# A change to a kernel

A Trainium2 kernel in raw Bass. Each change is traced through the code before it is run; then its result is given, and at the end why.

## The inputs

From the reference program:

~~~python
D_MODEL = 1024
BATCH = 1
SEQ = 128
DEPTH = 2
DEC_BATCH = 1
DEC_SEQ = 512
PAST_LEN = 256
GRID_W = 64
HEAD_DIM = 64
A_HEADS = 8
A_KV_HEADS = 2
B_HEADS = 8
C_HEADS = 16
A_WIDTH = A_HEADS * HEAD_DIM
A_KV_WIDTH = A_KV_HEADS * HEAD_DIM
B_WIDTH = B_HEADS * HEAD_DIM
C_WIDTH = C_HEADS * HEAD_DIM
DECAY_LORA = 64
ICLR_LORA = 64
GATE_LORA = 128
B_SHIFT_WIDTH = 3 * B_WIDTH + 2 * DECAY_LORA + 2 * ICLR_LORA + GATE_LORA
EVEN_IN = A_WIDTH + 2 * A_KV_WIDTH + B_SHIFT_WIDTH
EVEN_SPLITS = (A_WIDTH, A_WIDTH + A_KV_WIDTH, A_WIDTH + 2 * A_KV_WIDTH)
B_SPLITS = (B_WIDTH, 2 * B_WIDTH, 3 * B_WIDTH, 3 * B_WIDTH + DECAY_LORA, 3 * B_WIDTH + 2 * DECAY_LORA,
            3 * B_WIDTH + 2 * DECAY_LORA + ICLR_LORA, 3 * B_WIDTH + 2 * DECAY_LORA + 2 * ICLR_LORA)
NA_ROWS = 8
NA_COLS = 16
D_FF = 2816
N_EXPERTS = 8
TOP_K = 2
D_EXPERT = 1408
N_EVEN = (DEPTH + 1) // 2
N_ODD = DEPTH // 2
Q_BLOCK = 128
ROPE_THETA = 10000.0
EPS = 1e-6
GN_EPS = 64e-5
NEG_INF = -1e30
~~~

The reference program's inputs, by name, type and shape:

~~~text
x_prompt: float32 [1, 128, 1024]
x_sample: float32 [1, 512, 1024]
cache_a_k: float32 [1, 1, 256, 2, 64]
cache_a_v: float32 [1, 1, 256, 2, 64]
state_b_fwd: float32 [1, 1, 8, 64, 64]
state_b_bwd: float32 [1, 1, 8, 64, 64]
cache_c_k: float32 [1, 1, 256, 16, 64]
cache_c_v: float32 [1, 1, 256, 16, 64]
c: float32 [1, 1024]
c_ctx: float32 [1024]
ada_w: float32 [2, 1024, 6144]
ada_b: float32 [2, 6144]
norm1_g: float32 [2, 1024]
norm2_g: float32 [2, 1024]
final_norm_g: float32 [1024]
w_in_e: float32 [1, 1024, 2688]
w_out_e: float32 [1, 1024, 1024]
a_q_gain: float32 [1, 64]
a_k_gain: float32 [1, 64]
b_mu: float32 [1, 1920]
b_w0: float32 [1, 2, 512]
b_w2: float32 [1, 2, 64, 512]
b_a0: float32 [1, 2, 512]
b_a2: float32 [1, 2, 64, 512]
b_g2: float32 [1, 128, 512]
b_kk: float32 [1, 512]
b_ka: float32 [1, 512]
b_rk: float32 [1, 8, 64]
b_ln_g: float32 [1, 512]
b_ln_b: float32 [1, 512]
ffn_w_gu: float32 [1, 1024, 5632]
ffn_w_dn: float32 [1, 2816, 1024]
w_in_o: float32 [1, 1024, 3072]
w_out_o: float32 [1, 1024, 1024]
c_rpb: float32 [1, 16, 15, 31]
router_w: float32 [1, 1024, 8]
router_b: float32 [1, 8]
moe_w_gu: float32 [1, 8, 1024, 2816]
moe_w_dn: float32 [1, 8, 1408, 1024]
~~~

## The kernel

This version passes the check below. Parts that the changes do not touch are left out, as marked.

~~~python
from contextlib import ExitStack
import numpy as np
import concourse.bass as bass
from concourse import mybir
ALU = mybir.AluOpType
ACT = mybir.ActivationFunctionType
AX = mybir.AxisListType
F32 = mybir.dt.float32
F32R = mybir.dt.float32r
I32 = mybir.dt.int32
U32 = mybir.dt.uint32
P = 128
D = 1024
NT = 5
T = NT * P
J = D // P
HD = 64
# ... lines 18 to 24 left out
ZT = ZB // P
# ... lines 26 to 39 left out
ECH = 352
class Signal:
    def __init__(self, nc, ctx, name):
        self.sem = ctx.enter_context(nc.semaphore(name))
        self.base = 0
    def at(self, n):
        return self.base + n
class Kit:
    def __init__(self, nc, ctx, I, O):
        self.nc, self.ctx, self.I, self.O = nc, ctx, I, O
        self.signals, self.buffers, self.retired = {}, 0, []
    def sig(self, name, own=False):
        if name not in self.signals:
            self.signals[name] = self.retired.pop() if self.retired and not own else Signal(self.nc, self.ctx, name)
        return self.signals[name]
# ... lines 55 to 60 left out
    def sb(self, ctx, name, shape, dt=F32):
        return ctx.enter_context(self.nc.sbuf_tensor(self.unique(name), shape, dt))
    def ps(self, ctx, name, shape, dt=F32):
        return ctx.enter_context(self.nc.psum_tensor(self.unique(name), shape, dt))
# ... lines 65 to 74 left out
    def __init__(self, K, ctx, chunks, units, width, sources, hi, lo, parts=1):
        self.parts = parts
        self.K, self.chunks, self.units, self.width = K, chunks, units, width
# ... lines 78 to 96 left out
        for cols, src in self.sources(c, k):
# ... lines 98 to 136 left out
        for s, sig in enumerate(self.landed):
# ... lines 138 to 143 left out
    def each_unit(self, eng, step, behind={}):
        def chunk(c, first=False):
# ... lines 146 to 149 left out
        chunk(0, first=True)
# ... lines 151 to 184 left out
class Modulation:
    CH, HJ, LAYER = 512, J // 2, 6 * D // 512
    def __init__(self, K, ctx, first, pairs, ring, banks):
        self.K, self.first, self.pairs, self.ring, self.banks = K, first, pairs, ring, banks
        self.w = K.sb(ctx, "ada_w", [P, ring, self.HJ * self.CH])
        self.bias = K.sb(ctx, "ada_bias", [P, pairs, self.CH])
# ... lines 191 to 218 left out
        at = (l * self.LAYER + k) * self.CH
# ... lines 220 to 257 left out
    nc, I = K.nc, K.I
# ... lines 259 to 299 left out
    def __init__(self, K, ctx, layer, which, bank, store=None):
        self.K, self.layer, self.which, self.bank, self.store = K, layer, which, bank, store
# ... lines 302 to 311 left out
        self.turned, self.hi, self.lo = K.sig("norm_turned"), K.sig("norm_hi"), K.sig("norm_lo")
        self.stored = K.sig("norm_stored")
    def load(self, sp):
        K, l = self.K, self.layer
# ... lines 316 to 332 left out
        K = self.K
# ... lines 334 to 395 left out
    def __init__(self, K, rows, blocks, first, bank, flip=None):
        self.K, self.rows, self.blocks, self.first, self.bank, self.flip = K, rows, blocks, first, bank, flip
# ... lines 398 to 467 left out
def output_stage(K, layer, gate_row, w, rows, units, turn=None, hi=None, lo=None):
# ... lines 469 to 522 left out
        bank = K.ps(ctx, "norm_bank", [P, 2, 512])
# ... lines 524 to 542 left out
def ffn_stage(K):
    HALF, NB = 256, D_FF // P
# ... lines 545 to 611 left out
        W = T + 3
# ... lines 613 to 615 left out
        bank = K.ps(ctx, "shift_bank", [P, 2, 1024])
# ... lines 617 to 679 left out
class Attention:
    PIECES = ((0, 4, 0), (0, 5, 4), (1, 4, 0), (1, 7, 4))
    def __init__(self, K, ctx, heads, items, biased, bias_ready=None, flip=None):
        self.bias_ready, self.flip = bias_ready, flip
        self.K, self.heads, self.items, self.biased = K, heads, items, biased
# ... lines 685 to 687 left out
        self.bank = K.ps(ctx, "att_pieces", [P, 512])
        self.q = K.sb(ctx, "q_stack", [P, 2, NT * P], F32R)
        self.k = K.sb(ctx, "k_stack", [P, 2, 2, (NT + 2) * P], F32R)
        self.rows = [K.sb(ctx, f"rows_doubled{r}", [P, (to - first) * P]) for r, (_, to, first) in enumerate(self.PIECES)]
# ... lines 692 to 703 left out
    def piece_pe(self, pe, h, r):
        n = len(self.PIECES) * h + r
        which, to, first = self.PIECES[r]
# ... lines 707 to 709 left out
        for b in range(first, to):
            rows = self.rows[r][:, (b - first) * P:(b - first + 1) * P]
# ... lines 712 to 717 left out
    def double(self, pool, h, r):
        n = len(self.PIECES) * h + r
        which, to, first = self.PIECES[r]
        if h:
            pool.wait_ge(self.pieced.sem, self.pieced.at(n - len(self.PIECES) + 1))
        tiles, at = to - first, 0
        for src, m in self.heads[h]["qk"[which]]:
# ... lines 725 to 734 left out
    def piece_act(self, a, h, r):
        n = len(self.PIECES) * h + r
        which, to, first = self.PIECES[r]
        cols, w = slice(first * P, to * P), (to - first) * P
# ... lines 739 to 741 left out
    def piece_dve(self, dve, h, r):
        n = len(self.PIECES) * h + r
        which, to, first = self.PIECES[r]
        cols, w = slice(first * P, to * P), (to - first) * P
# ... lines 746 to 795 left out
    def exps(self, a):
        n = len(self.items)
        self.first_head(a, self.piece_act)
        for i in range(n + 2):
# ... lines 800 to 808 left out
            if i < n:
# ... lines 810 to 813 left out
                src = self.sb if self.biased else self.s
# ... lines 815 to 839 left out
                        dve.wait_ge(self.bias_ready.sem, self.bias_ready.at(it["head"] + 1))
                        dve.tensor_tensor(sb[:, 0:512], s[:, 0:512], it["bias"], ALU.add).then_inc(self.biasd.sem, 1)
# ... lines 842 to 858 left out
def even_attention_stage(K, z):
    I, O = K.I, K.O
# ... lines 861 to 967 left out
def attention_block(K, at, sync=None, gpsimd=None):
# ... lines 969 to 1004 left out
def odd_attention_stage(K, z, flip):
    I, O = K.I, K.O
    DR = 14
    with ExitStack() as ctx:
# ... lines 1009 to 1057 left out
        with ExitStack() as att:
            NB = 2
            bias = K.sb(att, "bias", [P, NB, DR, HD])
# ... lines 1061 to 1063 left out
            for h in range(C_HEADS):
                cols = slice(h * HD, (h + 1) * HD)
                vcols = slice(2 * D + h * HD, 2 * D + (h + 1) * HD)
                heads.append({"q": [(z[:, :, cols], NT)], "k": [(z[:, :, D + h * HD:D + (h + 1) * HD], NT), (kc[:, :, cols], 2)]})
                for t in range(NT):
                    it = {"values": [z[:, 0, vcols]], "out": z[:, t, cols], "head": h, "bias": None}
                    if t:
                        first = 6 - 2 * (t - 1)
                        it.update(values=[z[:, u, vcols] for u in range(1, NT)] + [vc[:, u, cols] for u in range(2)],
                                  bias=bias[:, h % NB, first:first + 8, :].rearrange("p r c -> p (r c)"))
                    items.append(it)
            at = Attention(K, att, heads, items, biased=True, bias_ready=s_masked, flip=flip)
            def load_bias(sp):
                sp.dma_start(outside[:], I["const_outside"]).then_inc(loaded.sem, 16)
                for h in range(C_HEADS):
                    if h >= NB:
                        sp.wait_ge(at.biasd.sem, at.biasd.at(2 * NT * (h - NB + 1)))
                    for r in range(2):
                        src = bass.AP(tensor=K.rpb_rows.tensor, offset=K.rpb_rows.offset + (h * 15 + 1 - r) * P,
                                      ap=[[1, HD], [P, DR], [1, HD]])
                        sp.dma_start(bias[r * HD:(r + 1) * HD, h % NB], src).then_inc(landed[h % NB].sem, 16)
            def mask_bias(pool, h):
# ... lines 1086 to 1089 left out
                out = outside[:].rearrange("p (o c) -> p o c", o=1).broadcast_to([P, DR, HD])
                pool.tensor_tensor(b, b, out, ALU.add).then_inc(s_masked.sem, 1)
            attention_block(K, at, load_bias, mask_bias)
            loaded.base += 16
            s_masked.base += C_HEADS
            for s in landed:
                s.base += 32 * (C_HEADS // NB)
def rwkv_stage(K, zs):
# ... lines 1098 to 1104 stand in the diff
    with ExitStack() as ctx:
        V = K.sb(ctx, "v_rows", [P, NT, CT * P])
        Y = K.sb(ctx, "y_chan", [P, CT, T])
        mask = K.sb(ctx, "masks", [P, 2, 2 * P])
        ST = K.sb(ctx, "state", [P, 2, CT, HD])
        SZ = K.sb(ctx, "state_zero", [P, HD])
        w2 = K.sb(ctx, "w2", [P, 2, CT * P])
        vec = K.sb(ctx, "channel_vectors", [P, 12, CT])
        KKG, KA, RK, LG, LB, W0, A0, OMKA, KEPS, GEPS = 0, 1, 2, 3, 4, 5, 7, 9, 10, 11
        ones2 = K.sb(ctx, "head_ones", [P, P])
        loaded = K.sig("loaded")
        s_turned, s_copied, s_spill = K.sig("qk_turned"), K.sig("qk_copied"), K.sig("x_moved")
        with ExitStack() as first:
            sin = K.sb(first, "state_in", [HD, 2, B_HEADS, HD])
            bank = K.ps(first, "rwkv_bank", [P, 2, 512])
            with nc.Block() as block:
                @block.sync
                def _(sp):
# ... lines 1123 to 1125 left out
                    for n, (w, d) in enumerate((("b_w2", 0), ("b_w2", 1), ("b_a2", 0), ("b_a2", 1))):
                        sp.dma_start(w2[HD * d:HD * d + HD, n // 2], I[w][0, d]).then_inc(loaded.sem, 16)
                    sp.dma_start(mask[:], I["const_masks"]).then_inc(loaded.sem, 16)
                    sp.dma_start(ones2[:], I["const_head_ones"]).then_inc(loaded.sem, 16)
# ... lines 1130 to 1151 left out
                def _(a):
                    a.activation(zs[:, WD, :], zs[:, WD, :], ACT.Tanh)
                    for t in range(NT):
                        a.wait_ge(s_turned.sem, s_turned.at(t + 1))
                        a.activation(V[:, t, :], bank[:, t % 2, :], ACT.Copy).then_inc(s_copied.sem, 1)
                    for d in range(2):
                        n = NT + d
                        a.wait_ge(s_turned.sem, s_turned.at(n + 1))
                        a.activation(ST[:, d], bank[:, n % 2, 0:CT * HD].rearrange("p (c i) -> p c i", c=CT), ACT.Copy).then_inc(s_copied.sem, 1)
# ... lines 1161 to 1172 left out
        with ExitStack() as scan:
            xf = K.x[:].rearrange("p t d -> p (t d)")
            ZR = [[K.sb(scan, f"zr{d}", [P, NT, 2, P]) for d in range(2)],
                  [xf[:, 2 * T * d:2 * T * (d + 1)].rearrange("p (c a n) -> p c a n", c=NT, a=2) for d in range(2)]]
            Kt = [[K.sb(scan, f"kt{d}", [P, T])[:] for d in range(2)], [xf[:, (4 + d) * T:(5 + d) * T] for d in range(2)]]
            Bt = [[K.sb(scan, f"bt{d}", [P, T])[:] for d in range(2)], [xf[:, (6 + d) * T:(7 + d) * T] for d in range(2)]]
            em = [[K.sb(scan, f"em{par}{d}", [P, NT]) for d in range(2)] for par in range(2)]
            half_end = K.sb(scan, "half_end", [P, NT])
# ... lines 1181 to 1194 stand in the diff
                K.sig("rw_" + n) for n in names)
# ... lines 1196 to 1202 stand in the diff
                return ap[:, c * P:(c + 1) * P]
            def z_r(ct, d, c):
                return ZR[ct % 2][d][:, c]
            def chunks(ap):
# ... lines 1207 to 1254 stand in the diff
                    pool.wait_ge(s_sig.sem, s_sig.at(8 * ct + 4 * d + 2))
                    pool.tensor_scalar(lw[:], lw[:], -DECAY, None, ALU.mult).then_inc(s_lw.sem, 1)
                return f
            def scan_dve(d):
                def f(dve, ct):
                    n = 2 * ct + d
                    dve.wait_ge(s_lw.sem, s_lw.at(n + 1))
                    for c in range(NT):
                        dve.tensor_tensor_scan(cols(L, c), K.ones[:].broadcast_to([P, P]), cols(lw, c), 0.0, ALU.mult, ALU.add).then_inc(s_scan.sem, 1)
                    dve.wait_ge(s_scan.sem, s_scan.at(NT * (n + 1)))
                    dve.tensor_scalar(half_end[:], chunks(L)[:, :, P - 1], 0.5, None, ALU.mult).then_inc(s_half.sem, 1)
                return f
            def rate_pool(d):
                def f(pool, ct):
                    n = 2 * ct + d
                    pool.wait_ge(s_sig.sem, s_sig.at(8 * ct + 4 * d + 4))
                    pool.tensor_scalar(kd[:], al[:], vec[:, KA, ct:ct + 1], vec[:, OMKA, ct:ct + 1], ALU.mult, ALU.add).then_inc(s_kd.sem, 1)
                    pool.wait_ge(s_kd.sem, s_kd.at(3 * n + 1))
                    pool.tensor_tensor(kd[:], kd[:], zs[:, K0 + ct, :], ALU.mult).then_inc(s_kd.sem, 1)
                    pool.wait_ge(s_kk.sem, s_kk.at(ct + 1))
                    pool.tensor_tensor(al[:], al[:], kk[:], ALU.mult).then_inc(s_kd.sem, 1)
                return f
            def centre_dve(d):
                def f(dve, ct):
                    dve.wait_ge(s_half.sem, s_half.at(2 * ct + d + 1))
                    h = half_end[:].rearrange("p (c o) -> p c o", o=1).broadcast_to([P, NT, P])
                    if d == 0:
                        dve.tensor_tensor(chunks(Lm), chunks(L), h, ALU.subtract).then_inc(s_lm.sem, 1)
                    else:
                        dve.tensor_tensor(chunks(Lx), h, chunks(L), ALU.subtract).then_inc(s_lx.sem, 1)
                return f
            def other_pool(d):
                def f(pool, ct):
                    n = 2 * ct + d
                    if d == 0:
                        pool.wait_ge(s_lm.sem, s_lm.at(n + 1))
                        pool.tensor_tensor(Lx[:], Lm[:], lw[:], ALU.subtract).then_inc(s_lx.sem, 1)
                    else:
                        pool.wait_ge(s_lx.sem, s_lx.at(n + 1))
                        pool.tensor_tensor(Lm[:], Lx[:], lw[:], ALU.add).then_inc(s_lm.sem, 1)
                return f
            def middle_act(d):
                def f(a, ct):
                    a.wait_ge(s_half.sem, s_half.at(2 * ct + d + 1))
                    if ct >= 2:
                        a.wait_ge(c_st.sem, c_st.at(2 * NS * (ct - 1)))
                    a.activation(em[ct % 2][d][:], half_end[:], ACT.Exp).then_inc(s_exp.sem, 1)
                return f
            def exps_act(d):
                def f(a, ct):
                    n = 2 * ct + d
                    a.wait_ge(s_lm.sem, s_lm.at(n + 1))
                    a.wait_ge(s_lx.sem, s_lx.at(n + 1))
                    a.activation(L[:], Lm[:], ACT.Exp, scale=-1.0).then_inc(s_exp.sem, 1)
                    a.wait_ge(s_exp.sem, s_exp.at(4 * n + 2))
                    a.activation(Lm[:], Lm[:], ACT.Exp).then_inc(s_exp.sem, 1)
                    a.activation(Lx[:], Lx[:], ACT.Exp).then_inc(s_exp.sem, 1)
                return f
            def tilde_dve(d):
                def f(dve, ct):
                    n, par = 2 * ct + d, ct % 2
                    dve.wait_ge(s_exp.sem, s_exp.at(4 * n + 4))
                    dve.wait_ge(s_kd.sem, s_kd.at(3 * n + 3))
                    dve.wait_ge(s_kk.sem, s_kk.at(ct + 1))
                    if ct >= 2:
                        dve.wait_ge(c_y.sem, c_y.at(2 * NS * (ct - 1)))
                    elif ct == 1 and d == 0:
                        dve.wait_ge(s_spill.sem, s_spill.at(16))
                    dve.tensor_tensor(ZR[par][d][:, :, 1, :], chunks_of(zs[:, R0 + ct, :]), chunks(Lm), ALU.mult).then_inc(s_tilde.sem, 1)
                    dve.scalar_tensor_tensor(ZR[par][d][:, :, 0, :], chunks(kk), -1.0, chunks(Lx), ALU.mult, ALU.mult).then_inc(s_tilde.sem, 1)
# ... lines 1325 to 1337 stand in the diff
                s = NS * ct + i
                return 2 * s + d, s, ORDER[d][i], s % 2
            def head(hh):
                return slice(HD * hh, HD * hh + HD)
# ... lines 1342 to 1358 stand in the diff
                        mm = pe.matmul(pM[:, hh, 2 * n * P:2 * (n + 1) * P], op[ct % 2][d][head(hh), c * P:(c + 1) * P], zr, start=True, stop=True)
                mm.then_inc(u_m.sem, 1)
# ... lines 1361 to 1395 stand in the diff
                if q >= 2:
                    pe.wait_ge(c_out.sem, c_out.at(q - 1))
                for hh in range(2):
                    pe.matmul(pC[:, d, hh * HD:(hh + 1) * HD], AM[:, par, d, hh, 2 * P:3 * P], V[:, c, ct * P + hh * HD:ct * P + (hh + 1) * HD],
                              start=hh == 0, stop=False)
                mm = pe.matmul(pC[:, d, 0:P], z_r(ct, d, c)[:, 0, :], Sm[:, d, :], start=False, stop=True)
                mm.then_inc(c_r.sem, 1)
# ... lines 1403 to 1409 stand in the diff
            def chain_end(pe, ct, i, d):
                q, s, c, par = unit(ct, i, d)
                pe.wait_ge(c_ub.sem, c_ub.at(q + 1))
                pe.wait_ge(u_kb.sem, u_kb.at(q + 1))
                for hh in range(2):
                    out = pC[head(hh), d, P:P + HD]
                    v = V[:, c, ct * P + hh * HD:ct * P + (hh + 1) * HD]
                    pe.matmul(out, KB[:, par, d, P + hh * HD:P + (hh + 1) * HD], Ub[:, d, hh * HD:(hh + 1) * HD], start=True, stop=False)
                    mm = pe.matmul(out, KB[:, par, d, hh * HD:(hh + 1) * HD], v, start=False, stop=True)
                mm.then_inc(c_end.sem, 1)
                for hh in range(2):
                    out = pC[head(hh), d, 0:P]
                    v = V[:, c, ct * P + hh * HD:ct * P + (hh + 1) * HD]
                    pe.matmul(out, Ub[:, d, hh * HD:(hh + 1) * HD], AM[:, par, d, hh, P:2 * P], start=True, stop=False)
                    pe.matmul(out, v, AM[:, par, d, hh, 3 * P:4 * P], start=False, stop=False)
                mm = pe.matmul(pC[:, d, 0:P], Sm[:, d, :], z_r(ct, d, c)[:, 1, :], start=False, stop=True)
                mm.then_inc(c_y.sem, 1)
            def kb_act(a, ct, i, d):
                q, s, c, par = unit(ct, i, d)
# ... lines 1429 to 1451 stand in the diff
                if q >= 2:
                    a.wait_ge(c_y.sem, c_y.at(q - 1))
                a.activation(Ub[:, d, :], pC[:, d, 0:P], ACT.Copy).then_inc(c_ub.sem, 1)
            def masks_dve(dve, ct, i, d):
                q, s, c, par = unit(ct, i, d)
# ... lines 1457 to 1480 stand in the diff
                if q >= 2:
                    dve.wait_ge(c_st.sem, c_st.at(q - 1))
                    dve.wait_ge(c_y.sem, c_y.at(q - 1))
                start = ST[:, d, ct, :] if i < NS - 1 else SZ[:]
                start = start.rearrange("p (o i) -> p o i", o=1).broadcast_to([P, 2, HD])
                dve.scalar_tensor_tensor(Sm[:, d, :].rearrange("p (h i) -> p h i", h=2), start, em[ct % 2][d][:, c:c + 1],
                                         ones2[:].rearrange("p (h i) -> p h i", h=2), ALU.mult, ALU.mult).then_inc(c_s.sem, 1)
            def rb_dve(dve, ct, i, d):
                q, s, c, par = unit(ct, i, d)
                dve.wait_ge(c_r.sem, c_r.at(q + 1))
                dve.tensor_copy(Rb[:, d, :], pC[:, d, 0:P]).then_inc(c_rb.sem, 1)
            def end_dve(dve, ct, i, d):
                q, s, c, par = unit(ct, i, d)
                dve.wait_ge(c_y.sem, c_y.at(q + 1))
                start = ST[:, d, ct, :] if i < NS - 1 else SZ[:]
                dve.scalar_tensor_tensor(tmp[:, d, :], start, em[ct % 2][d][:, c:c + 1], pC[:, d, P:P + HD], ALU.mult, ALU.add).then_inc(c_sum.sem, 1)
                dve.wait_ge(c_sum.sem, c_sum.at(q + 1))
                dve.tensor_scalar(ST[:, d, ct, :], tmp[:, d, :], em[ct % 2][d][:, c:c + 1], None, ALU.mult).then_inc(c_st.sem, 1)
                y, p = Y[:, ct, c * P:(c + 1) * P], pC[:, d, 0:P]
                other = 2 * (NS * ct + ORDER[1 - d].index(c)) + 1 - d
                if other > q:
                    dve.tensor_copy(y, p).then_inc(c_out.sem, 1)
                else:
# ... lines 1504 to 1521 stand in the diff
                        for link in chain.get(l, ()):
# ... lines 1523 to 1546 stand in the diff
                        q, s, c, par = unit(ct, i, d)
# ... lines 1548 to 1565 stand in the diff
            so = K.sb(last, "state_out", [HD, 2, B_HEADS, HD])
            pN = K.ps(last, "p_sums", [P, 1024])
            pQ = K.ps(last, "p_squares", [P, 1024])
            pG = K.ps(last, "p_gate", [P, 1024])
            pS = K.ps(last, "p_states", [P, 512])
            names = ("rk", "sumpe", "mean", "sq", "varpe", "var", "rstd", "gate", "hi")
            g_sig = {n: K.sig("gn_" + n) for n in names}
# ... lines 1573 to 1671 left out
def route_stage(K, expert_of):
    nc, I = K.nc, K.I
    E = N_EXP
    with ExitStack() as ctx:
        bank = K.ps(ctx, "norm_bank", [P, 2, 512])
# ... lines 1677 to 1683 left out
        mask, ones = K.sb(ctx, "earlier", [P, P]), K.sb(ctx, "all_ones", [P, P])
# ... lines 1685 to 1689 left out
        cnt, nt, incl = (K.sb(ctx, n, [P, E]) for n in ("count", "tiles", "tiles_end"))
# ... lines 1691 to 1696 left out
        steps = [0]
        with nc.Block() as block:
# ... lines 1699 to 1710 left out
            def _(a):
                norm.squares(a)
                for n in range(2 * NT):
                    a.wait_ge(norm.turned.sem, norm.turned.at(n + 1))
                    t, half = divmod(n, 2)
                    src = bank[:, n % 2, :].rearrange("p (j n) -> p j n", j=4)
# ... lines 1717 to 1819 left out
def experts_stage(K, expert_of):
    nc, I = K.nc, K.I
    CH, KU = D_EXPERT // ECH, J // 2
    GU, DN = CH * KU, D_EXPERT // P
# ... lines 1824 to 1827 left out
    with ExitStack() as ctx:
# ... lines 1829 to 1837 left out
        pG, pU = K.ps(ctx, "p_gates", [P, 2, 512]), K.ps(ctx, "p_ups", [P, 2, 512])
        pT, pD = K.ps(ctx, "p_turned", [P, 2, 512]), K.ps(ctx, "p_down", [P, 2, 512])
# ... lines 1840 to 1850 left out
        with nc.Block() as block:
            @block.sync
            def _(sp):
                with sp.Fori(0, SLOT_TILES) as tile:
                    e = sp.value_load(expert_of[0:1, bass.ds(tile, 1)], min_val=0, max_val=N_EXP - 1)
                    for u in range(NU):
                        sp.wait_ge(s_lo.sem, s_lo.at(tile * NU + (u - MRAW + 1)))
                        s = u % MRAW
                        if u < GU:
                            c, k = divmod(u, KU)
                            for b in range(2):
                                src = wgu[bass.ds(e, 1), :, 2 * k + b, :, c * ECH:(c + 1) * ECH].rearrange("e p h n -> p (e h) n")
                                sp.dma_start(gu(raw, u)[:, b], src).then_inc(landed[s].sem, 16)
                        else:
                            src = wdn[bass.ds(e, 1), :, u - GU, :].rearrange("e p n -> p (e n)")
# ... lines 1866 to 2023 left out
    nc, I, O = K.nc, K.I, K.O
# ... lines 2025 to 2033 left out
        s_sq, s_mean, s_rstd, s_out, s_store = K.sig("norm_square"), K.sig("norm_mean"), K.sig("norm_rstd"), K.sig("norm_h"), K.sig("ada_stored0")
# ... lines 2035 to 2092 left out
        K = Kit(nc, ctx, I, O)
        K.mods = K.dram("mods", [2, 12 * D])
        K.h_rows = K.dram("h_rows", [T, D])
        K.x_rows = K.dram("x_rows", [P, NT, D])
        K.rpb_rows = K.dram("rpb_rows", [C_HEADS * 15, P])
        K.tokens_of_slots = K.dram("tokens_of_slots", [SLOTS, 1], I32)
        K.y_slots = K.dram("y_slots", [(SLOT_TILES + 1) * P, D])
        K.x = K.sb(ctx, "x", [P, NT, D])
        K.ident = K.sb(ctx, "ident", [P, P])
        K.cond = K.sb(ctx, "cond_silu", [P, J, 2])
        K.ones = K.sb(ctx, "ones", [P, 1])
        K.minus_half = K.sb(ctx, "minus_half", [P, 1])
        K.slot = K.sb(ctx, "slot_of_choice", [P, 2, NT], I32)
        K.weight = K.sb(ctx, "weight_of_choice", [P, 2, NT])
# ... lines 2107 to 2116 left out
                zs = K.sb(mixed, "zs", [P, ZT, T])
# ... lines 2118 to 2144 left out
    before, upto = p[:, None] < p[None, :], p[:, None] <= p[None, :]
# ... lines 2146 to 2182 left out
~~~

## The check

Each version is built for the chip and then run in the instruction-level simulator with its race detector on. The run must end, and the outputs must be finite and agree with the reference within bounds. A version can fail by a data race, a semaphore race, a deadlock, NaN or inf, wrong values, a read of memory that it has not written, or a refusal by the build. The simulator fills memory that was never written with NaN and refuses most reads of bytes that still belong to an earlier tile.

## Change 1, to the kernel above

~~~diff
--- before.py
+++ after.py
@@ -1098,7 +1098,7 @@
     nc, I, O = K.nc, K.I, K.O
     CT = B_HEADS * HD // P
     ORDER = ((1, 2, 3, 4, 0), (4, 3, 2, 1, 0))
-    LEVELS = 6
+    LEVELS, SLOTS_OF_STEP = 6, 8
     NS = NT
     PIECES = ((0, 512), (512, T))
     R0, K0, V0, WD, AD, GD = 0, 4, 8, 12, 13, 14
@@ -1181,14 +1181,18 @@
             kk, rs = K.sb(scan, "kk", [P, T]), K.sb(scan, "kk_rs", [P, T])
             lw, al, L, Lm, Lx, kd = (K.sb(scan, n, [P, T]) for n in ("log_decay", "iclr", "L", "L_centred", "L_before", "kd"))
             AM = K.sb(scan, "a_masked", [P, 2, 2, 2, 512])
-            X = K.sb(scan, "a_power", [P, 2, 2, 2, 2, P])
-            W = K.sb(scan, "inverse_so_far", [P, 2, 2, 2, P])
+            AX = K.sb(scan, "a_turned", [P, 2, 2, 2, P])
+            XW = K.sb(scan, "powers_inverse", [P, 2, 2, 2, 3, HD])
             TF = K.sb(scan, "inverse_t", [P, 2, 2, 2, P])
+            PT = K.sb(scan, "inverse_parts", [P, 2, 2, 2, HD])
             KB = K.sb(scan, "kb_rows", [P, 2, 2, 2 * P])
             Sm = K.sb(scan, "state_mid", [P, 2, P])
             Rb, Ub = K.sb(scan, "rhs", [P, 2, P]), K.sb(scan, "u", [P, 2, P])
             tmp = K.sb(scan, "state_sum", [P, 2, HD])
-            pU = [K.ps(scan, f"p_unit{d}", [P, 3, 512]) for d in range(2)]
+            pA = [K.ps(scan, f"p_powers{d}", [P, 512]) for d in range(2)]
+            pI = K.ps(scan, "p_inverse", [P, 512])
+            pM = K.ps(scan, "p_products", [P, 2, 512])
+            pX = K.ps(scan, "p_turned", [P, 512])
             pC = K.ps(scan, "p_chain", [P, 2, 512])
             names = ("raw", "sq", "prod", "eps", "rs", "kk", "sig", "lw", "scan", "half", "lm", "lx", "exp", "kd", "tilde")
             (s_raw, s_sq, s_prod, s_eps, s_rs, s_kk, s_sig, s_lw, s_scan, s_half, s_lm, s_lx, s_exp, s_kd, s_tilde) = (
@@ -1196,7 +1200,9 @@
             u_rest = K.sig("un_rest")
             names = ("xk", "a", "am", "xt", "x0", "kb", "tt0")
             (u_xk, u_m, u_am, u_xt, u_x0, u_kb, u_tt0) = (K.sig("un_" + n) for n in names)
-            u_sq, u_xw, u_iv, u_tt = ([K.sig(f"un_{n}{d}") for d in range(2)] for n in ("squared", "power", "times", "inverse"))
+            u_cleared = K.sig("un_cleared")
+            u_sq, u_iv, u_xw, u_tt, u_ab, u_pt, u_c, u_fin = ([K.sig(f"un_{n}{d}") for d in range(2)] for n in (
+                "squared", "times", "power", "inverse", "parts", "parts_copied", "corner", "inverted"))
             names = ("s", "r", "rb", "u", "ub", "end", "y", "sum", "state", "out")
             (c_s, c_r, c_rb, c_u, c_ub, c_end, c_y, c_sum, c_st, c_out) = (K.sig("ch_" + n) for n in names)
             def cols(ap, c):
@@ -1207,48 +1213,54 @@
                 return ap[:].rearrange("p (c n) -> p c n", c=NT)
             def cols_of(ct):
                 return slice(ct * P, (ct + 1) * P)
-            def pair_pe(pe, ct, k, lhs, rhs):
-                if k == 1:
-                    pe.wait_ge(s_eps.sem, s_eps.at(2 * ct + 2))
-                elif ct or k:
-                    pe.wait_ge(s_sig.sem, s_sig.at(8 * ct + 2 * max(k - 1, 0)))
-                if ct:
-                    q = 2 * (NS * (ct - 1) + PAIR_STEP[k]) + 1
-                    pe.wait_ge(u_x0.sem, u_x0.at(q + 1))
-                for i, (a, b) in enumerate(PIECES):
-                    pe.matmul(pU[i][:, 2, 0:b - a], lhs, rhs[:, a:b], start=True, stop=True).then_inc(s_prod.sem, 1)
+            reader = {"turned": None, "inverse": None}
+            def wait_read(pe, bank, signal, count):
+                if reader[bank] is not None:
+                    pe.wait_ge(reader[bank][0].sem, reader[bank][0].at(reader[bank][1]))
+                reader[bank] = signal, count
+            def pair_pe(pe, ct, k, i, lhs, rhs):
+                a, b = PIECES[i]
+                if k == 0:
+                    wait_read(pe, "turned", s_eps, 2 * ct + i + 1)
+                else:
+                    wait_read(pe, "turned", s_sig, 8 * ct + 2 * (k - 1) + i + 1)
+                pe.matmul(pX[:, 0:b - a], lhs, rhs[:, a:b], start=True, stop=True).then_inc(s_prod.sem, 1)
             def squares_act(a, ct):
                 if ct:
                     a.wait_ge(s_tilde.sem, s_tilde.at(8 * ct))
                 a.activation(kk[:], zs[:, K0 + ct, :], ACT.Copy, scale=vec[:, KKG, ct:ct + 1]).then_inc(s_raw.sem, 1)
                 a.activation(rs[:], zs[:, K0 + ct, :], ACT.Square, scale=vec[:, KKG, ct:ct + 1]).then_inc(s_sq.sem, 1)
-            def norm_pe(pe, ct):
-                pe.wait_ge(s_sq.sem, s_sq.at(ct + 1))
-                pair_pe(pe, ct, 0, ones2[:], rs)
-            def norm_act(a, ct):
-                for i, (x, y) in enumerate(PIECES):
+            def norm_pe(i):
+                def f(pe, ct):
+                    pe.wait_ge(s_sq.sem, s_sq.at(ct + 1))
+                    pair_pe(pe, ct, 0, i, ones2[:], rs)
+                return f
+            def norm_act(i):
+                def f(a, ct):
+                    x, y = PIECES[i]
                     a.wait_ge(s_prod.sem, s_prod.at(10 * ct + i + 1))
-                    a.activation(lw[:, x:y], pU[i][:, 2, 0:y - x], ACT.Sqrt, bias=vec[:, KEPS, 0:1]).then_inc(s_eps.sem, 1)
+                    a.activation(lw[:, x:y], pX[:, 0:y - x], ACT.Sqrt, bias=vec[:, KEPS, 0:1]).then_inc(s_eps.sem, 1)
+                return f
             def norm_dve(dve, ct):
                 dve.wait_ge(s_eps.sem, s_eps.at(2 * ct + 2))
                 dve.reciprocal(rs[:], lw[:]).then_inc(s_rs.sem, 1)
                 dve.wait_ge(s_rs.sem, s_rs.at(ct + 1))
                 dve.wait_ge(s_raw.sem, s_raw.at(ct + 1))
                 dve.tensor_tensor(kk[:], kk[:], rs[:], ALU.mult).then_inc(s_kk.sem, 1)
-            def lora_pe(d, w):
+            def lora_pe(d, w, i):
                 rows = slice(HD * d, HD * d + HD)
-                return lambda pe, ct: pair_pe(pe, ct, 1 + 2 * d + w, w2[rows, w, cols_of(ct)], zs[rows, WD + w, :])
-            def lora_act(d, w):
+                return lambda pe, ct: pair_pe(pe, ct, 1 + 2 * d + w, i, w2[rows, w, cols_of(ct)], zs[rows, WD + w, :])
+            def lora_act(d, w, i):
                 def f(a, ct):
-                    if w == 0:
+                    if w == 0 and i == 0:
                         if d:
                             a.wait_ge(s_tilde.sem, s_tilde.at(8 * ct + 4))
                         else:
                             a.wait_ge(s_rs.sem, s_rs.at(ct + 1))
                     out, bias = ((lw, W0), (al, A0))[w]
-                    for i, (x, y) in enumerate(PIECES):
-                        a.wait_ge(s_prod.sem, s_prod.at(10 * ct + 2 + 4 * d + 2 * w + i + 1))
-                        a.activation(out[:, x:y], pU[i][:, 2, 0:y - x], ACT.Sigmoid, bias=vec[:, bias + d, ct:ct + 1]).then_inc(s_sig.sem, 1)
+                    x, y = PIECES[i]
+                    a.wait_ge(s_prod.sem, s_prod.at(10 * ct + 2 + 4 * d + 2 * w + i + 1))
+                    a.activation(out[:, x:y], pX[:, 0:y - x], ACT.Sigmoid, bias=vec[:, bias + d, ct:ct + 1]).then_inc(s_sig.sem, 1)
                 return f
             def decay_pool(d):
                 def f(pool, ct):
@@ -1325,13 +1337,13 @@
                     dve.tensor_tensor(Kt[par][d], kd[:], L[:], ALU.mult).then_inc(s_tilde.sem, 1)
                     dve.tensor_tensor(Bt[par][d], al[:], L[:], ALU.mult).then_inc(s_tilde.sem, 1)
                 return f
-            PREP = [((0, 1), "act", squares_act), ((0, 3), "pe", norm_pe), ((0, 3), "act", norm_act), ((0, 5), "dve", norm_dve)]
-            for d, i in ((0, 1), (1, 3)):
-                PREP += [((i, 1), "pe", lora_pe(d, 0)), ((i, 1), "act", lora_act(d, 0)), ((i, 2), "pool", decay_pool(d)),
-                         ((i, 3), "pe", lora_pe(d, 1)), ((i, 3), "act", lora_act(d, 1)), ((i, 4), "dve", scan_dve(d)),
-                         ((i, 5), "pool", rate_pool(d)), ((i, 5), "dve", centre_dve(d)), ((i, 6), "pool", other_pool(d)),
-                         ((i, 6), "act", middle_act(d)), ((i + 1, 2), "act", exps_act(d)), ((i + 1, 5), "dve", tilde_dve(d))]
-            PAIR_STEP = (0, 1, 1, 3, 3)
+            PREP = [(0, "act", squares_act)] + [(1 + i, who, f(i)) for i in range(2) for who, f in (("pe", norm_pe), ("act", norm_act))]
+            PREP += [(3, "dve", norm_dve)]
+            for d, at in ((0, 4), (1, 19)):
+                PREP += [(at + 2 * w + i, who, f(d, w, i)) for w in range(2) for i in range(2) for who, f in (("pe", lora_pe), ("act", lora_act))]
+                PREP += [(at + 2, "pool", decay_pool(d)), (at + 4, "dve", scan_dve(d)), (at + 5, "dve", centre_dve(d)),
+                         (at + 5, "pool", rate_pool(d)), (at + 6, "pool", other_pool(d)),
+                         (at + 6, "act", middle_act(d)), (at + 8, "act", exps_act(d)), (at + 11, "dve", tilde_dve(d))]
             def chunks_of(ap):
                 return ap.rearrange("p (c n) -> p c n", c=NT)
             def unit(ct, i, d):
@@ -1342,17 +1354,11 @@
             def products_pe(pe, ct, i, d):
                 q, s, c, par = unit(ct, i, d)
                 pe.wait_ge(s_tilde.sem, s_tilde.at(8 * ct + 4 * d + 4))
-                if s:
-                    pe.wait_ge(u_tt[d].sem, u_tt[d].at(LEVELS * s))
-                pX, pM = pU[d][:, 2, :], pU[d][:, 0:2, :]
-                pairs = [k for k in range(5) if PAIR_STEP[k] < i] if ct + 1 < CT else []
-                last, k = (ct + 1, pairs[-1]) if pairs else (ct, 4)
-                if k == 0:
-                    pe.wait_ge(s_eps.sem, s_eps.at(2 * last + 2))
-                else:
-                    pe.wait_ge(s_sig.sem, s_sig.at(8 * last + 2 * k))
-                pe.transpose(pX[:, 2 * P:3 * P], cols(Kt[ct % 2][d], c), K.ident[:])
-                pe.transpose(pX[:, 3 * P:4 * P], cols(Bt[ct % 2][d], c), K.ident[:]).then_inc(u_xk.sem, 1)
+                wait_read(pe, "turned", u_kb, q + 1)
+                pe.transpose(pX[:, 0:P], cols(Kt[ct % 2][d], c), K.ident[:])
+                pe.transpose(pX[:, P:2 * P], cols(Bt[ct % 2][d], c), K.ident[:]).then_inc(u_xk.sem, 1)
+                if q:
+                    pe.wait_ge(u_rest.sem, u_rest.at(2 * q))
                 for n, op in enumerate((Bt, Kt)):
                     for hh in range(2):
                         zr = z_r(ct, d, c)[head(hh)].rearrange("p a n -> p (a n)")
@@ -1361,35 +1367,61 @@
             def turn_pe(pe, ct, i, d):
                 q, s, c, par = unit(ct, i, d)
                 pe.wait_ge(u_am.sem, u_am.at(q + 1))
-                pe.wait_ge(u_kb.sem, u_kb.at(q + 1))
+                wait_read(pe, "turned", u_x0, q + 1)
                 for hh in range(2):
-                    mm = pe.transpose(pU[d][:, 2, hh * P:(hh + 1) * P], AM[:, par, d, hh, 0:P], K.ident[:])
+                    mm = pe.transpose(pX[:, hh * P:(hh + 1) * P], AM[:, par, d, hh, 0:P], K.ident[:])
                 mm.then_inc(u_xt.sem, 1)
+            def powers_bank(d):
+                return pA[d][:, 0:2 * P].rearrange("p (h x n) -> p h x n", h=2, x=2)
+            def inverse_bank():
+                return pI[:, 0:P].rearrange("p (h n) -> p h n", h=2)
             def level_pe(pe, ct, i, d, l):
                 q, s, c, par = unit(ct, i, d)
-                pA, pI = pU[d][:, 0, :], pU[d][:, 1, :]
+                if l >= LEVELS:
+                    return corner_pe(pe, ct, i, d, l)
+                cur, out = l % 2, powers_bank(d)
+                def x(hh, b):
+                    return AX[head(b), par, d, hh, head(b)] if l == 0 else XW[head(b), cur, d, hh, 2, :]
+                def xt(hh, b):
+                    return AM[head(b), par, d, hh, head(b)] if l == 0 else XW[head(b), cur, d, hh, 0, :]
                 if l == 0:
                     pe.wait_ge(u_x0.sem, u_x0.at(q + 1))
-                    pe.wait_ge(u_rest.sem, u_rest.at(2 * q + 2))
                 else:
-                    pe.wait_ge(u_xw[d].sem, u_xw[d].at(LEVELS * s + l))
-                cur = l % 2
-                if l < LEVELS:
+                    pe.wait_ge(u_xw[d].sem, u_xw[d].at((LEVELS - 1) * s + l))
+                if l < LEVELS - 1:
                     for hh in range(2):
-                        x = X[:, cur, d, hh, 1, :]
-                        xt = AM[:, par, d, hh, 0:P] if l == 0 else X[:, cur, d, hh, 0, :]
-                        if l < LEVELS - 1:
-                            pe.matmul(pA[:, 2 * hh * P:(2 * hh + 1) * P], x, xt, start=True, stop=True)
-                        mm = pe.matmul(pA[:, (2 * hh + 1) * P:(2 * hh + 2) * P], xt, x, start=True, stop=True)
+                        if l < LEVELS - 2:
+                            for b in range(2):
+                                pe.matmul(out[head(b), hh, 0, :], x(hh, b), xt(hh, b), start=True, stop=True)
+                        for b in range(2):
+                            mm = pe.matmul(out[head(b), hh, 1, :], xt(hh, b), x(hh, b), start=True, stop=True)
                     mm.then_inc(u_sq[d].sem, 1)
                 if l:
                     if l == 1:
-                        pe.wait_ge(u_tt0.sem, u_tt0.at(q + 1))
+                        pe.wait_ge(u_tt0.sem, u_tt0.at(2 * q + 2))
                     else:
                         pe.wait_ge(u_tt[d].sem, u_tt[d].at(LEVELS * s + l - 1))
+                    wait_read(pe, "inverse", u_tt[d], LEVELS * s + l + (l == LEVELS - 1))
                     for hh in range(2):
-                        mm = pe.matmul(pI[:, hh * P:(hh + 1) * P], X[:, cur, d, hh, 1, :], W[:, cur, d, hh, :], start=True, stop=True)
+                        for b in range(2):
+                            mm = pe.matmul(inverse_bank()[head(b), hh, :], x(hh, b), XW[head(b), cur, d, hh, 1, :], start=True, stop=True)
                     mm.then_inc(u_iv[d].sem, 1)
+            def corner_pe(pe, ct, i, d, l):
+                q, s, c, par = unit(ct, i, d)
+                near, far = head(d), head(1 - d)
+                if l == LEVELS:
+                    pe.wait_ge(u_tt[d].sem, u_tt[d].at(LEVELS * (s + 1)))
+                    for hh in range(2):
+                        pe.matmul(pA[d][near, hh * HD:(hh + 1) * HD], AX[far, par, d, hh, near], TF[far, par, d, hh, far], start=True, stop=True)
+                    for hh in range(2):
+                        mm = pe.matmul(pA[d][near, P + hh * HD:P + (hh + 1) * HD], TF[:, par, d, hh, near], K.ident[:, near], start=True, stop=True)
+                    mm.then_inc(u_ab[d].sem, 1)
+                else:
+                    pe.wait_ge(u_pt[d].sem, u_pt[d].at(s + 1))
+                    wait_read(pe, "inverse", u_fin[d], s + 1)
+                    for hh in range(2):
+                        mm = pe.matmul(pI[near, hh * HD:(hh + 1) * HD], PT[near, d, 1, hh, :], PT[near, d, 0, hh, :], start=True, stop=True)
+                    mm.then_inc(u_c[d].sem, 1)
             def chain_r(pe, ct, i, d):
                 q, s, c, par = unit(ct, i, d)
                 pe.wait_ge(c_s.sem, c_s.at(q + 1))
@@ -1403,7 +1435,9 @@
             def chain_u(pe, ct, i, d):
                 q, s, c, par = unit(ct, i, d)
                 pe.wait_ge(c_rb.sem, c_rb.at(q + 1))
-                pe.wait_ge(u_tt[d].sem, u_tt[d].at(LEVELS * (s + 1)))
+                pe.wait_ge(u_fin[d].sem, u_fin[d].at(s + 1))
+                if q < 2:
+                    pe.wait_ge(u_cleared.sem, u_cleared.at(1))
                 for hh in range(2):
                     mm = pe.matmul(pC[:, d, hh * HD:(hh + 1) * HD], TF[:, par, d, hh, :], Rb[:, d, hh * HD:(hh + 1) * HD], start=True, stop=True)
                 mm.then_inc(c_u.sem, 1)
@@ -1429,23 +1463,21 @@
                 a.wait_ge(u_xk.sem, u_xk.at(q + 1))
                 if q >= 4:
                     a.wait_ge(c_y.sem, c_y.at(q - 3))
-                a.activation(KB[:, par, d, :], pU[d][:, 2, 2 * P:4 * P], ACT.Copy).then_inc(u_kb.sem, 1)
+                a.activation(KB[:, par, d, :], pX[:, 0:2 * P], ACT.Copy).then_inc(u_kb.sem, 1)
             def power_act(a, ct, i, d):
                 q, s, c, par = unit(ct, i, d)
                 a.wait_ge(u_xt.sem, u_xt.at(q + 1))
-                if s:
-                    a.wait_ge(u_iv[d].sem, u_iv[d].at(LEVELS * s))
-                a.activation(X[:, 0, d, :, 1, :], pU[d][:, 2, 0:2 * P].rearrange("p (h n) -> p h n", h=2), ACT.Copy).then_inc(u_x0.sem, 1)
+                a.activation(AX[:, par, d].rearrange("p h n -> p (h n)"), pX[:, 0:2 * P], ACT.Copy).then_inc(u_x0.sem, 1)
             def level_act(a, ct, i, d, l):
                 q, s, c, par = unit(ct, i, d)
-                a.wait_ge(u_sq[d].sem, u_sq[d].at(LEVELS * s + l + 1))
-                if l:
-                    a.wait_ge(u_iv[d].sem, u_iv[d].at(LEVELS * s + l - 1))
                 if l < LEVELS - 1:
-                    out, src = X[:, (l + 1) % 2, d].rearrange("p h x n -> p (h x n)"), pU[d][:, 0, :]
-                else:
-                    out, src = X[:, (l + 1) % 2, d, :, 1, :], pU[d][:, 0, :].rearrange("p (h x n) -> p h x n", h=2, x=2)[:, :, 1, :]
-                a.activation(out, src, ACT.Copy).then_inc(u_xw[d].sem, 1)
+                    a.wait_ge(u_sq[d].sem, u_sq[d].at((LEVELS - 1) * s + l + 1))
+                    first = 0 if l < LEVELS - 2 else 1
+                    a.activation(XW[:, (l + 1) % 2, d, :, 2 * first::2, :], powers_bank(d)[:, :, first:, :], ACT.Copy).then_inc(u_xw[d].sem, 1)
+                elif l == LEVELS:
+                    near = head(d)
+                    a.wait_ge(u_ab[d].sem, u_ab[d].at(s + 1))
+                    a.activation(PT[near, d].rearrange("p x h n -> p (x h n)"), pA[d][near, 0:2 * P], ACT.Copy).then_inc(u_pt[d].sem, 1)
             def ub_act(a, ct, i, d):
                 q, s, c, par = unit(ct, i, d)
                 a.wait_ge(c_u.sem, c_u.at(q + 1))
@@ -1457,24 +1489,33 @@
                 dve.wait_ge(u_m.sem, u_m.at(q + 1))
                 if q >= 4:
                     dve.wait_ge(c_y.sem, c_y.at(q - 3))
-                dve.tensor_tensor(AM[:, par, d, :, 0:P], pU[d][:, 0:2, 0:P], mask[:, d:d + 1, 0:P].broadcast_to([P, 2, P]), ALU.mult).then_inc(u_am.sem, 1)
+                dve.tensor_tensor(AM[:, par, d, :, 0:P], pM[:, :, 0:P], mask[:, d:d + 1, 0:P].broadcast_to([P, 2, P]), ALU.mult).then_inc(u_am.sem, 1)
             def masks_rest_dve(dve, ct, i, d):
                 q, s, c, par = unit(ct, i, d)
-                dve.tensor_tensor(AM[:, par, d, :, P:2 * P], pU[d][:, 0:2, P:2 * P], mask[:, d:d + 1, P:2 * P].broadcast_to([P, 2, P]),
+                dve.tensor_tensor(AM[:, par, d, :, P:2 * P], pM[:, :, P:2 * P], mask[:, d:d + 1, P:2 * P].broadcast_to([P, 2, P]),
                                   ALU.mult).then_inc(u_rest.sem, 1)
-                dve.tensor_tensor(AM[:, par, d, :, 2 * P:4 * P], pU[d][:, 0:2, 2 * P:4 * P], mask[:, d:d + 1, :].broadcast_to([P, 2, 2 * P]),
+                dve.tensor_tensor(AM[:, par, d, :, 2 * P:4 * P], pM[:, :, 2 * P:4 * P], mask[:, d:d + 1, :].broadcast_to([P, 2, 2 * P]),
                                   ALU.mult).then_inc(u_rest.sem, 1)
             def inverse_dve(dve, ct, i, d, l):
                 q, s, c, par = unit(ct, i, d)
-                dve.wait_ge(u_iv[d].sem, u_iv[d].at(LEVELS * s + l))
-                if l == 1:
-                    dve.wait_ge(u_tt0.sem, u_tt0.at(q + 1))
-                else:
-                    dve.wait_ge(u_tt[d].sem, u_tt[d].at(LEVELS * s + l - 1))
-                out = W[:, (l + 1) % 2, d] if l < LEVELS else TF[:, par, d]
-                if l == LEVELS and q >= 4:
-                    dve.wait_ge(c_y.sem, c_y.at(q - 3))
-                dve.tensor_tensor(out, W[:, l % 2, d], pU[d][:, 1, 0:2 * P].rearrange("p (h n) -> p h n", h=2), ALU.add).then_inc(u_tt[d].sem, 1)
+                if l < LEVELS:
+                    dve.wait_ge(u_iv[d].sem, u_iv[d].at((LEVELS - 1) * s + l))
+                    if l == 1:
+                        dve.wait_ge(u_tt0.sem, u_tt0.at(2 * q + 2))
+                    else:
+                        dve.wait_ge(u_tt[d].sem, u_tt[d].at(LEVELS * s + l - 1))
+                if l < LEVELS - 1:
+                    dve.tensor_tensor(XW[:, (l + 1) % 2, d, :, 1, :], XW[:, l % 2, d, :, 1, :], inverse_bank(), ALU.add).then_inc(u_tt[d].sem, 1)
+                elif l == LEVELS - 1:
+                    if q >= 4:
+                        dve.wait_ge(c_y.sem, c_y.at(q - 3))
+                    for b in range(2):
+                        dve.tensor_tensor(TF[head(b), par, d, :, head(b)], XW[head(b), l % 2, d, :, 1, :], inverse_bank()[head(b)],
+                                          ALU.add).then_inc(u_tt[d].sem, 1)
+                elif l == LEVELS + 1:
+                    near, far = head(d), head(1 - d)
+                    dve.wait_ge(u_c[d].sem, u_c[d].at(s + 1))
+                    dve.tensor_copy(TF[near, par, d, :, far], inverse_bank()[near]).then_inc(u_fin[d].sem, 1)
             def state_dve(dve, ct, i, d):
                 q, s, c, par = unit(ct, i, d)
                 dve.wait_ge(s_exp.sem, s_exp.at(8 * ct + 4 * d + 1))
@@ -1504,18 +1545,20 @@
                     dve.wait_ge(c_out.sem, c_out.at(other + 1))
                     dve.tensor_tensor(y, p, y, ALU.add).then_inc(c_out.sem, 1)
             steps = [(ct, i) for ct in range(CT) for i in range(NS)]
-            def walk(eng, name, starts, level, chain):
+            def walk(eng, name, ahead, level, chain):
                 def prepare(ct, slot=None):
                     for at, who, piece in PREP:
                         if who == name and slot in (None, at):
                             piece(eng, ct)
+                def start(n, l):
+                    if n < len(steps):
+                        for piece, d in ahead.get(l, ()):
+                            piece(eng, *steps[n], d)
                 prepare(0)
+                for l in range(SLOTS_OF_STEP):
+                    start(0, l)
                 for n in range(len(steps) + 1):
-                    for start in starts:
-                        for d in range(2):
-                            if n < len(steps):
-                                start(eng, *steps[n], d)
-                    for l in range(LEVELS + 1):
+                    for l in range(SLOTS_OF_STEP):
                         for d in range(2):
                             if n < len(steps):
                                 level(eng, *steps[n], d, l)
@@ -1523,24 +1566,26 @@
                             for d in range(2):
                                 if n:
                                     link(eng, *steps[n - 1], d)
+                        start(n + 1, l)
                         if n < len(steps) and steps[n][0] + 1 < CT:
-                            prepare(steps[n][0] + 1, (steps[n][1], l))
+                            prepare(steps[n][0] + 1, SLOTS_OF_STEP * steps[n][1] + l)
             with nc.Block() as block:
                 @block.tensor
                 def _(pe):
-                    walk(pe, "pe", (products_pe, turn_pe), level_pe, {0: (chain_r,), 2: (chain_u,), 4: (chain_end,)})
+                    walk(pe, "pe", {4: ((products_pe, 0),), 5: ((products_pe, 1), (turn_pe, 0)), 6: ((turn_pe, 1),)},
+                         level_pe, {0: (chain_r,), 1: (chain_u,), 3: (chain_end,)})
                 @block.scalar
                 def _(a):
-                    def level(a, ct, i, d, l):
-                        if l < LEVELS:
-                            level_act(a, ct, i, d, l)
-                    walk(a, "act", (kb_act, power_act), level, {2: (ub_act,)})
+                    walk(a, "act", {4: ((kb_act, 0),), 5: ((kb_act, 1), (power_act, 0)), 6: ((power_act, 1),)}, level_act, {1: (ub_act,)})
                 @block.vector
                 def _(dve):
+                    dve.memset(TF[:], 0.0).then_inc(u_cleared.sem, 1)
+                    dve.wait_ge(u_cleared.sem, u_cleared.at(1))
                     def level(dve, ct, i, d, l):
                         if l:
                             inverse_dve(dve, ct, i, d, l)
-                    walk(dve, "dve", (masks_dve, masks_rest_dve), level, {0: (state_dve, rb_dve), 4: (end_dve,)})
+                    walk(dve, "dve", {4: ((masks_dve, 0), (masks_rest_dve, 0)), 5: ((masks_dve, 1), (masks_rest_dve, 1))},
+                         level, {0: (state_dve, rb_dve), 3: (end_dve,)})
                 @block.gpsimd
                 def _(pool):
                     def first_power(pool, ct, i, d):
@@ -1548,18 +1593,23 @@
                         pool.wait_ge(u_am.sem, u_am.at(q + 1))
                         if s:
                             pool.wait_ge(u_tt[d].sem, u_tt[d].at(LEVELS * s))
-                        eye = K.ident[:].rearrange("p (o n) -> p o n", o=1).broadcast_to([P, 2, P])
-                        pool.tensor_tensor(W[:, 1, d], AM[:, par, d, :, 0:P], eye, ALU.add).then_inc(u_tt0.sem, 1)
-                    walk(pool, "pool", (first_power,), lambda *x: None, {})
+                        for b in range(2):
+                            if q or b:
+                                pool.wait_ge(u_tt0.sem, u_tt0.at(2 * q + b))
+                            eye = K.ident[head(b), head(b)].rearrange("p (o n) -> p o n", o=1).broadcast_to([HD, 2, HD])
+                            pool.tensor_tensor(XW[head(b), 1, d, :, 1, :], AM[head(b), par, d, :, head(b)], eye, ALU.add).then_inc(u_tt0.sem, 1)
+                    walk(pool, "pool", {6: ((first_power, 0), (first_power, 1))}, lambda *x: None, {})
             for s, n in ((s_raw, 1), (s_sq, 1), (s_prod, 10), (s_eps, 2), (s_rs, 1), (s_kk, 1), (s_sig, 8), (s_lw, 2), (s_scan, 2 * NT),
                          (s_half, 2), (s_lm, 2), (s_lx, 2), (s_exp, 8), (s_kd, 6), (s_tilde, 8)):
                 s.base += n * CT
+            u_cleared.base += 1
             u_rest.base += 4 * len(steps)
-            for s in (u_xk, u_m, u_am, u_xt, u_x0, u_kb, u_tt0, c_s, c_r, c_rb, c_u, c_ub, c_end, c_y, c_sum, c_st, c_out):
+            u_tt0.base += 4 * len(steps)
+            for s in (u_xk, u_m, u_am, u_xt, u_x0, u_kb, c_s, c_r, c_rb, c_u, c_ub, c_end, c_y, c_sum, c_st, c_out):
                 s.base += 2 * len(steps)
             for d in range(2):
-                for sig in (u_sq[d], u_xw[d], u_iv[d], u_tt[d]):
-                    sig.base += LEVELS * len(steps)
+                for sig, n in ((u_sq, LEVELS - 1), (u_iv, LEVELS - 1), (u_xw, LEVELS - 1), (u_tt, LEVELS), (u_ab, 1), (u_pt, 1), (u_c, 1), (u_fin, 1)):
+                    sig[d].base += n * len(steps)
         with ExitStack() as last:
             a1, a2, a3 = (K.sb(last, n, [P, T]) for n in ("gn_a", "gn_b", "gn_c"))
             g2 = K.sb(last, "g2", [P, CT * P])
~~~

### Trace

1. The hunks, in order.
- `SLOTS_OF_STEP` = 8 is added.
- SBUF: `X`, `W` give way to `AX`, `XW`, `PT`. PSUM: `pU` gives way to `pA`, `pI`, `pM`, `pX`.
- New signals: `u_cleared`, `u_ab`, `u_pt`, `u_c`, `u_fin`.
- `wait_read` guards `pX` and `pI`; norm and lora go one piece at a time through `pX`.
- `PREP` is renumbered by slot.
- `products_pe`, `turn_pe` use `pX`, `pM`; `level_pe` works on 64×64 blocks; `corner_pe` is new.
- `chain_u` waits on `u_fin`.
- ScalarE and VectorE pieces follow the new buffers and counts.
- `walk` starts step n+1 in slots 4 to 6; `TF` is cleared; `first_power` is split; bases change.

2. Space. PSUM banks: 2+1+2+1+2 = 8, the limit. SBUF per partition: 8192+4096 bytes before, 4096+6144+2048 now, both 12288. The number of free semaphores cannot be formed from the printed lines.

3. The name `AX`. The assignment makes `AX` local to `rwkv_stage`. No printed line of that function uses it as the axis list; lines 1573 to 1671 are left out.

4. Can `pX` be overwritten before it is read? Each write waits for the reader recorded by the previous write. TensorE order in step 0: norm pieces (readers `s_eps` 2ct+1, 2ct+2), slot 4 `products_pe` d=0 (`u_kb` q+1) then a lora piece, slot 5 products d=1, turn d=0, lora, slot 6 turn d=1, lora, slot 7 lora. ScalarE runs `kb_act` 0, lora, `kb_act` 1, `power_act` 0, lora, `power_act` 1, lora, lora, the same order. `s_prod` gets 10 and `s_sig` 8 per ct, as the bases say. Lora matmuls of different row halves are separated by these waits too.

5. `pM`. Unit q writes after `u_rest.at(2 * q)`; unit 1 waits for 2, unit 39 for 78. For d=1 no wait on `u_am` of unit q-1 precedes the write, since `turn_pe` 0 comes later in slot 5. The two `masks_rest_dve` instructions follow `masks_dve` on VectorE. The Trainium skill, page "VectorE: DVE Perf Modes", states that a held next op does not start until the pipe empties, and warns that this is no fence for written data. The earlier access here is a read, and the count of 2q, raised by the later `masks_rest_dve`, covers it.

6. `pA[d]`. Level l≥1 waits `u_xw` 5s+l, the copy of level l-1. Level 5 waits 5s+5, before the corner writes at l=6. Level 7 waits `u_pt` s+1, before level 0 of the next step. ScalarE is the only reader.

7. `pI`. `u_tt[d]` gets one increment for l=1..4 and two at l=5, six per step. The recorded readers are 6s+l, 6s+6 at l=5, and `u_fin` s+1 at l=7. For s=0: l=1 d=1 waits `u_tt[0]` 1, l=7 d=0 waits `u_tt[1]` 6, and the next l=1 d=0 waits `u_fin[1]` 1. For s=19 the last values are 120 and 20, equal to the bases added.

8. Row tiles in one bank. b=0 (rows and output partitions 0 to 63) and b=1 (64 to 127) are issued back to back into one bank with no wait. The Trainium skill, page "PSUM — Partial Sum Buffer", quotes the vendor that different row tiles may not use one bank at once, while its measured collision is for one bank × quadrant of one tiling mode. `out[head(b), ...]` keeps the two in different quadrants. In `corner_pe` the first pair uses rows `far`; the second pair uses all 128 rows through `TF[:, par, d, hh, near]`, which is not another row tile of that mode. All these matmuls have `start=True, stop=True`, so cleared written-bits cost nothing.

9. `XW` planes 0 and 2. `level_act` l=0..3 writes both, l=4 only plane 2; level 4 reads plane 0 from l=3 and level 5 needs plane 2 only. The wait on `u_iv` is removed. `u_sq` 5s+l+1 comes from a matmul issued after the inverse matmuls of level l-1, and matmuls complete in program order, so the overwrite is covered.

10. `XW` plane 1. `first_power` writes buffer 1 after `u_tt` 6s, which follows both reads at l=5 of the previous step. `u_tt0` gets two per unit, waited at 2q+2, 80 in all = `4 * len(steps)`. `inverse_dve` l waits `u_iv` 5s+l and its own previous result. Its bytes lie between ScalarE's planes 0 and 2 and are disjoint from them.

11. `AX`, `AM`, `KB`, `PT`. `power_act` overwrites `AX[par, d]`, last read at l=6 two steps back, after `u_xt` from a later transpose. `masks_dve` and `kb_act` in slot 4 of step n wait `c_y` q-3, produced in slot 3 of step n. `PT[near, d]` is written after `u_ab` and read on the same partitions after `u_pt`.

12. `TF`. The memset writes every byte and VectorE waits on `u_cleared`. `TF[far, ..., near]` is never rewritten and stays zero. The corner reads after `u_tt` 6(s+1). `chain_u` reads after `u_fin` s+1. Rewrites at l=5 wait `c_y` q-3, and the l=7 copy follows that wait.

13. Values. I+N times powers 2, 4, 8, 16, 32 covers N^0..N^63, complete for a strictly triangular 64-block. Part 0 is `AX[far, near]`ᵀ·T_ff = AM_nf·T_ff. Part 1 is T_nnᵀ. Level 7 gives T_nn·AM_nf·T_ff, stored at `TF[near, ..., far]`. For d=0 the mask `before` (row < column) puts the nonzero corner at rows 0 to 63, columns 64 to 127, which is near, far. The line that assigns masks to directions is left out.

14. Deadlock. `tilde_dve` runs in slots 15 and 30; `products_pe` of the next ct is in slots 36 and 37. `lora_act(1, 0, 0)` in slot 19 needs tilde 8ct+4 from slot 15. `middle_act` (slot 10) and `tilde_dve` need `c_st`, `c_y` of ct-2, finished in slot 3. In slot 5 `turn_pe` 0 needs `kb_act` 1, which precedes `power_act` 0. The pool's slot 6 needs `u_am` and `u_tt` from slots 4 and 5. Each wait points to an earlier slot or an earlier place in the same slot.

15. Operands. VectorE takes one PSUM input per instruction. GpSimd touches SBUF only, both inputs on `head(b)`. Output start partitions are 0 or 64.

16. Weighing. No traced count, order or first read fails. The riskiest new access is the unwaited pair of row-tile matmuls into one bank of `pA` and `pI`, closed by `out[head(b), hh, 1, :]` and `inverse_bank()[head(b), hh, :]` keeping the quadrants apart; a check by whole bank would report it as a race. Next come the shadowed `AX` and the added semaphores. The version is expected to pass.

Verdict before the run: it passes the check (chance of passing: 69 in 100).

### Result

The version failed with a data race.

~~~text
RaceCondition: Serialization hazard (Pool instruction with Q7 core 0 reading SBUF partitions 64-79 then Pool instruction with Q7 core 4 reading SBUF partitions 64-79): the earlier instruction is Pool instruction #141 and engine Pool is only synchronized with Pool instructions through #140 when the current instruction issues; two Q7 cores both reading, or both writing, the same 16 SBUF partitions at the same time can corrupt data and hang the Pool engine (seen on trn2 hardware). Make the Pool engine wait for the earlier instruction's completion before it issues the current one.
Earlier instruction:
I-10551 :  PL TensorTensor wait:S[un_tt0]>=7 out=[dt.float32@powers_inverse_93_set+99520:[[1536, 64], [192, 2], [1, 64]]] in=[dt.float32@a_masked_91_set+265280:[[4096, 64], [512, 2], [1, 64]], dt.float32@ident_2_set+8256:[[128, 64], [0, 2], [1, 64]]] op=AluOpType.add  update:S[un_tt0]++1
Current instruction:
I-10553 :  PL TensorScalarPtr wait:S[rw_sig]>=10 out=[dt.float32@log_decay_85_set:[[640, 128], [1, 640]]] in=[dt.float32@log_decay_85_set:[[640, 128], [1, 640]], -0.6065306597126334] op0=AluOpType.mult reverse0=False op1=AluOpType.bypass reverse1=False apply_transpose=False is_tensor_scalar_addr=False is_scalar_tensor_tensor=False is_tensor_tensor_scan=False negate_second_output=False  update:S[rw_lw]++1
~~~

## Trying a fix

The earlier instruction is `first_power`: `un_tt0` >= 7 is 2q + b with q = 3, b = 1, the d=1 unit of step 1, started in slot 6 of step 0. Its operands start at partition 64, so core 0 serves 64-79. The current one is `decay_pool(0)` for ct = 1: `rw_sig` >= 10 is 8 + 2, at PREP slot 6. It covers 128 partitions, so core 4 serves 64-79. Nothing makes Pool wait for #141 between them; the split of `first_power` by `head(b)` set this off. Slots 21 and 24 (`decay_pool(1)`, `rate_pool(1)`) can follow a b=1 half the same way. A repair can have Pool wait for each half after issuing it. Placed in `first_power`, one wait covers every follower; a wait in `decay_pool` alone would miss slot 24.

~~~diff
--- before.py
+++ after.py
@@ -1595,8 +1595,7 @@
                             pool.wait_ge(u_tt[d].sem, u_tt[d].at(LEVELS * s))
                         for b in range(2):
-                            if q or b:
-                                pool.wait_ge(u_tt0.sem, u_tt0.at(2 * q + b))
                             eye = K.ident[head(b), head(b)].rearrange("p (o n) -> p o n", o=1).broadcast_to([HD, 2, HD])
                             pool.tensor_tensor(XW[head(b), 1, d, :, 1, :], AM[head(b), par, d, :, head(b)], eye, ALU.add).then_inc(u_tt0.sem, 1)
+                            pool.wait_ge(u_tt0.sem, u_tt0.at(2 * q + b + 1))
                     walk(pool, "pool", {6: ((first_power, 0), (first_power, 1))}, lambda *x: None, {})
             for s, n in ((s_raw, 1), (s_sq, 1), (s_prod, 10), (s_eps, 2), (s_rs, 1), (s_kk, 1), (s_sig, 8), (s_lw, 2), (s_scan, 2 * NT),
~~~

After each half Pool waits for 2q + b + 1, so no later Pool instruction meets an unfinished half; the wait after b=0 still stands before b=1, and orders it after earlier full-width work too. The counts run 1 to 80, matching the base, and each wait needs only Pool's own increment, so no deadlock is added. What may remain is a fault later in the run, such as the row-tile matmuls sharing a bank or the corner steps, which the stop may have hidden. Chance of passing: 82 in 100.

The patched version passed the check.

The pass confirms that waiting on each half's own completion removes the reported hazard and breaks no other check; a chip run was not made. The patch cures the fault: a real completion wait now follows every half. It gives up Pool's freedom to issue its next instruction before the second half is done. Waits in `decay_pool(0)` and `rate_pool(1)` could supply the order instead. The fix text was wrong to name slot 21: the halves issued before it, in slot 14, are waited for by TensorE at l=1 in slot 17 (`u_tt0` 2q+2), and `decay_pool(1)` waits for `s_sig` increments that follow TensorE's later lora products, so it was already ordered. Slot 24 was not, because the last half of slot 22 is first waited for in slot 25. The row-tile matmuls and corner steps named in the forecast raised nothing in this run.

## Why change 1 failed

Of two GpSimd instructions in which different Q7 cores both read, or both write, the same 16 partitions, the later must be ordered after the completion of the earlier one, even on disjoint bytes. The message states this rule, and the Trainium skill, page "GPSIMD Engine Reference", adds that consecutive Pool instructions are no barrier between cores. Before the change `first_power` covered all 128 partitions, so each core kept its own. The message reports corruption and hangs on trn2 hardware.

The trace in hindsight. Step 15 passed over the place: "GpSimd touches SBUF only, both inputs on `head(b)`." It checked operand legality and not the GpSimd neighbours of the new half-partition adds. Step 10 counted `u_tt0` only for its consumers and for byte overlap, and step 14 noted "The pool's slot 6" only for deadlock. None of them asked whether GpSimd instructions on disjoint tensors need an order.

The printed code showed the signal: the change itself adds `pool.wait_ge(u_tt0.sem, u_tt0.at(2 * q + b))` between adds that write disjoint bytes, so overlap of bytes is not the only reason for a wait between GpSimd instructions. Asking what follows the last add leads to `prepare`, which `walk` calls after `start(n + 1, l)` in the same slot.

The counts in steps 7 and 10 hold. Step 16 left the split `first_power` out of its ranking of risks, and its expected pass was wrong. The row-tile matmuls that it ranked riskiest stand unchanged in the patched version; the simulator pass settles nothing about them on a chip.

To carry over. When a change gives a GpSimd operand a start partition that differs from those of other GpSimd instructions, list the ones issued before and after it, whatever tensors they touch. Where a different core reads, or a different core writes, the same 16 partitions, check that the later instruction is ordered after the completion of the earlier one, by a direct wait or through other engines. A wait placed before each instruction of a loop leaves the last one unguarded.
